# A change to a kernel

A Trainium2 kernel in Tile. Each change is traced through the code before it is run; then its result is given, and at the end why.

## The inputs

From the reference program:

~~~python
D_MODEL = 1024
BATCH = 1
SEQ = 1024
DEPTH = 1
DEC_BATCH = 8
DEC_SEQ = 1
PAST_LEN = 8192
PAGE_SIZE = 128
D_A = D_MODEL
CHUNK = 128
GW_A = 128
G_A = D_A // GW_A
D_B = D_MODEL
H_B = 16
BW_B = D_B // H_B
CONV_W = 4
C_RG = 8.0
EPS = 1e-6
SPLIT_SIZES = (D_A, D_A, D_A, D_B, D_B, D_MODEL, D_MODEL)
SPLIT_IDX = tuple(int(s) for s in np.cumsum(SPLIT_SIZES)[:-1])
D_IN = int(sum(SPLIT_SIZES))
kernel_name = "hybrid_gmlp_rglru_decoder_step"
_drawn_inputs = setup_inputs
def setup_inputs(seed: int = 0) -> dict:
    key = jax.random.key(seed)
    ks = jax.random.split(key, 24)
    f32 = jnp.float32
    n = lambda k, shape, s: jax.random.normal(k, shape, f32) * s
    a0 = jax.random.uniform(ks[19], (DEPTH, D_B), f32, 0.9, 0.999)
    p = a0 ** (1.0 / C_RG)
    lam = jnp.log(p) - jnp.log1p(-p)
    return {
        "x_prompt": n(ks[0], (BATCH, SEQ, D_MODEL), 1.0),
        "x_sample": n(ks[1], (DEC_BATCH, DEC_SEQ, D_MODEL), 1.0),
        "c_prompt": n(ks[2], (BATCH, D_MODEL), 1.0),
        "c_sample": n(ks[3], (DEC_BATCH, D_MODEL), 1.0),
        "state_rglru_h": n(ks[4], (DEPTH, DEC_BATCH, D_B), 0.5),
        "state_conv": n(ks[5], (DEPTH, DEC_BATCH, CONV_W - 1, D_B), 1.0),
        "w_ada": n(ks[6], (DEPTH, D_MODEL, 3 * D_MODEL), 0.5 * D_MODEL ** -0.5),
        "b_ada": n(ks[7], (DEPTH, 3 * D_MODEL), 0.01),
        "norm_g": 1.0 + n(ks[8], (DEPTH, D_MODEL), 0.05),
        "w_in": n(ks[9], (DEPTH, D_MODEL, D_IN), D_MODEL ** -0.5),
        "v_norm_g": 1.0 + n(ks[10], (DEPTH, D_A), 0.05),
        "w_s": n(ks[11], (DEPTH, G_A, CHUNK, CHUNK), CHUNK ** -0.5),
        "b_s": 1.0 + n(ks[12], (DEPTH, G_A, CHUNK), 0.1),
        "conv_w": n(ks[13], (DEPTH, CONV_W, D_B), CONV_W ** -0.5),
        "conv_b": n(ks[14], (DEPTH, D_B), 0.01),
        "w_rg_a": n(ks[15], (DEPTH, H_B, BW_B, BW_B), BW_B ** -0.5),
        "b_rg_a": n(ks[16], (DEPTH, D_B), 0.01),
        "w_rg_x": n(ks[17], (DEPTH, H_B, BW_B, BW_B), BW_B ** -0.5),
        "b_rg_x": n(ks[18], (DEPTH, D_B), 0.01),
        "lam": lam,
        "w_pa": n(ks[20], (DEPTH, D_A, D_MODEL), D_A ** -0.5),
        "w_pb": n(ks[21], (DEPTH, D_B, D_MODEL), D_B ** -0.5),
        "w_out": n(ks[22], (DEPTH, D_MODEL, D_MODEL), D_MODEL ** -0.5),
        "final_g": 1.0 + n(ks[23], (D_MODEL,), 0.05),
    }
def setup_inputs(seed=0):
    import zlib
    import numpy as np
    out = dict(_drawn_inputs(seed))
    spreads = {}
    factors = {'b_s': 4.782, 'b_rg_a': 31.678, 'b_rg_x': 8.0}
    for name, (base, spread) in spreads.items():
        noise = np.random.default_rng([zlib.crc32(name.encode()), seed]).standard_normal(out[name].shape)
        drawn = base * np.exp(spread * noise) if base else spread * noise
        out[name] = __import__('jax').numpy.asarray(drawn.astype(out[name].dtype))
    for name, factor in factors.items():
        out[name] = (out[name] * factor).astype(out[name].dtype)
    return out
~~~

## The kernel

This version passes the check below. Parts that the changes do not touch are left out, as marked.

~~~python
from contextlib import ExitStack
import concourse.bass as bass
import concourse.tile as tile
from concourse import mybir
from concourse.masks import make_identity
from concourse._compat import with_exitstack
F32 = mybir.dt.float32
F32R = mybir.dt.float32r
AF = mybir.ActivationFunctionType
ALU = mybir.AluOpType
P = 128
D = 1024
KT = D // P
NP = 1024
NS = 8
T = NP + NS
NT = NP // P
CH = T // 3
QW = T // 4
QP = NP // 4
HT = T // 2
HD = 512
NF = 2
EPS = 1e-6
C_RG = 8.0
NSLOT = 36
O_U, O_V, O_GA, O_XB, O_GB, O_ZA, O_ZB = (i * D for i in range(7))
V_SH, V_SC, V_NG, V_CB, V_BE, V_BO, V_LAM, V_CW, V_END = 0, 8, 16, 24, 32, 40, 48, 56, 88
class InOrder:
    def __init__(self, tc, eng, on):
        self.tc, self.eng, self.on = tc, eng, on
    def __getattr__(self, name):
        f = getattr(self.eng, name)
        def call(*args, **kwargs):
            ins = f(*args, **kwargs)
            if self.on[0]:
                self.last = self.tc.keep_in_program_order(ins).ins
            return ins
        return call
# ... lines 40 to 74 left out
):
    nc = tc.nc
    in_order = [False]
    V, A, TE = (InOrder(tc, e, in_order) for e in (nc.vector, nc.scalar, nc.tensor))
    G, S = (InOrder(tc, e, in_order) for e in (nc.gpsimd, nc.sync))
    const = ctx.enter_context(tc.tile_pool(name="const", bufs=1))
    slots = ctx.enter_context(tc.tile_pool(name="slots", bufs=NSLOT))
    sml = ctx.enter_context(tc.tile_pool(name="sml", bufs=2))
    psp = [None]
    drm = ctx.enter_context(tc.tile_pool(name="drm", bufs=1, space=bass.MemoryType.DRAM))
    win = w_in[0]
    wada = w_ada[0]
    def ctile(shape, name, dt=F32):
        return const.tile(shape, dt, tag=name, name=name)
    def slot(name, shape=None, dt=F32):
        t = slots.tile([P, T], dt, tag="s", name=name)
        if shape is None:
            return t[:, 0:T]
        n = 1
        for d in shape[1:]:
            n *= d
        v = t[:, 0:n]
        if len(shape) == 3:
            v = v.rearrange("p (a b) -> p a b", a=shape[1])
        elif len(shape) == 4:
            v = v.rearrange("p (a b c) -> p a b c", a=shape[1], b=shape[2])
        return v
    def bank(name):
        if pairs_of_banks[0]:
            return pair_bank(name)[:, 0, :]
        return psp[0].tile([P, HD], F32, tag="ps", name=name)
    def pair_bank(name):
        return psp[0].tile([P, 2, HD], F32, tag="pp", name=name)
# ... lines 108 to 111 left out
    def new_phase(bufs=8):
        phase.close()
        pairs_of_banks[0] = bufs == 4
        psp[0] = phase.enter_context(
            tc.tile_pool(
                name="psp", bufs=bufs, space=bass.MemoryType.PSUM, reuse_waits="tile"
            )
        )
        for pool, name in ((wst, "wst"), (aux, "aux")):
            pool[0] = phase.enter_context(tc.tile_pool(name=name, bufs=4, reuse_waits="tile"))
    new_phase()
    def half_tile(name):
        return aux[0].tile([P, HT], F32, tag="fk", name=name, bufs=5 if pairs_of_banks[0] else 3)
    def tok8(tt):
        return tt // 2 * QW + tt % 2 * P
    def tok(tt):
        return (tt % 4) // 2 * QW + tt % 2 * P
    def split(hi, lo, src, eng=None):
        A.activation(hi, src, AF.Copy)
        (eng or V).tensor_tensor(lo, src, hi.bitcast(F32), ALU.subtract)
    last_w = [None]
    def load_raw(name, shape, parts):
        raw = wst[0].tile(shape, F32, tag="raw", name=f"raw_{name}", bufs=4)
        for dst, src in parts(raw):
            last_w[0] = S.dma_start(out=dst, in_=src).ins
        return raw
    def load_split(name, shape, parts):
        raw = load_raw(name, shape, parts)
        hi = wst[0].tile(shape, F32R, tag="wf", name=f"hi_{name}", bufs=4)
        lo = wst[0].tile(shape, F32R, tag="wf", name=f"lo_{name}", bufs=4)
        split(hi[:], lo[:], raw[:])
        return hi, lo
    def load_w(name, w2d, col):
        return load_split(
            name,
            [P, KT, P],
            lambda r: [(r[:], w2d[:, col : col + P].rearrange("(k p) n -> p k n", p=P))],
        )
# ... lines 150 to 168 left out
    def warm(n):
        for _ in range(n):
            TE.matmul(wup[:, 0:P], ident, ident, start=True, stop=True)
    pre_act = ctile([P, 2], "pre_act")
    A.activation(pre_act, nhalf, AF.Silu)
    def inv_rms(name, ss, rows, n, rs=None):
        ms = sml.tile([P, 8], F32, tag="ms", name=f"ms_{name}", bufs=4)
        if rs is None:
            rs = sml.tile([P, 8], F32, tag="rs", name=f"rs_{name}", bufs=4)
        V.tensor_scalar(ms[:rows, :n], ss, 1.0 / D, EPS, ALU.mult, ALU.add)
        G.tensor_tensor(
            rs[:rows, :n], ms[:rows, :n], nhalf[:rows, 0:1].broadcast_to([rows, n]), ALU.pow
        )
        return rs[:rows, :n]
    crow = sml.tile([72, P], F32, tag="rows", name="crow", bufs=4)
    nc.sync.dma_start(out=crow[0:64, :], in_=c_sample.rearrange("b (k p) -> (b k) p", p=P))
    nc.sync.dma_start(out=crow[64:72, :], in_=c_prompt.rearrange("b (k p) -> (b k) p", p=P))
    def ada_parts(kt, half):
        rows = wada[half * HD : (half + 1) * HD]
        return lambda r: [
            (
                r[:, :, j * P : (j + 1) * P],
                rows[:, j * D + kt * P : j * D + (kt + 1) * P].rearrange("(k p) n -> p k n", p=P),
            )
            for j in range(2)
        ]
    def ada_raw(kt):
        out = []
        for q in range(2):
            if kt < 8:
                raw = slot(f"raw_ada{kt}_{q}", [P, 4, 2 * P])
            else:
                raw = wst[0].tile([P, 4, 2 * P], F32, tag="raw", name=f"raw_ada{kt}_{q}", bufs=4)
            for dst, src in ada_parts(kt, q)(raw):
                last_w[0] = nc.sync.dma_start(out=dst, in_=src).ins
            out.append(raw)
        return out
    adas = {}
    def ada_hi(kt, q):
        hi = wst[0].tile([P, 4, 2 * P], F32R, tag="wf", name=f"hi_ada{kt}_{q}", bufs=4)
        A.activation(hi[:], adar[kt][q][:], AF.Copy)
        adas[kt, q] = [hi]
    def ada_lo(kt, q):
        lo = wst[0].tile([P, 4, 2 * P], F32R, tag="wf", name=f"lo_ada{kt}_{q}", bufs=4)
        V.tensor_tensor(lo[:], adar[kt][q][:], adas[kt, q][0][:].bitcast(F32), ALU.subtract)
        adas[kt, q].append(lo)
    def ada_split(kt, q):
        ada_hi(kt, q)
        ada_lo(kt, q)
# ... lines 218 to 230 left out
    def x_src(tt):
        return x_prompt[0, tt * P : (tt + 1) * P, :] if tt < NT else x_sample[:, 0, :]
    xts = {}
    def x_load(tt):
        if tt in (6, 7):
            xt = aux[0].tile([P, D], F32, tag="x", name=f"x{tt}", bufs=2)
        else:
            xt = slot(f"x{tt}", [P, D])[0 : P if tt < NT else NS]
        xts[tt] = xt
        if tt in (6, 7):
            with tc.issue_after(last_w[0]):
                last_w[0] = nc.sync.dma_start(out=xt, in_=x_src(tt)).ins
        else:
            last_w[0] = nc.sync.dma_start(out=xt, in_=x_src(tt)).ins
    xrs = {}
    def x_sq(tt):
        rows = P if tt < NT else NS
        ss = xrs[tt] = sml.tile([P, 1], F32, tag="ssx", name=f"ssx{tt}", bufs=4)[:rows]
        A.activation(junk[:rows], xts[tt], AF.Square, accum_out=ss)
    def x_ms(tt):
        xrs[tt] = inv_rms(f"x{tt}", xrs[tt], P if tt < NT else NS, 1)
    def x_rms(tt):
        x_sq(tt)
        x_ms(tt)
    def x_scale(tt, eng):
        eng.tensor_scalar(xts[tt], xts[tt], xrs[tt], None, ALU.mult)
    vec = ctile([P, V_END], "vec")
    def vec_load(eng, parts):
        a = parts[0][0]
        e = parts[-1][0] + parts[-1][1].shape[0] // P
        vrow = sml.tile([e - a, P], F32, tag="rows", name=f"vrow{a}", bufs=4)
# ... lines 262 to 282 left out
    def vec_fin(vrow, a, e):
        ps = bank(f"vec{a}")
        TE.transpose(ps[:, 0 : e - a], vrow, ident[0 : e - a, 0 : e - a])
        A.activation(vec[:, a:e], ps[:, 0 : e - a], AF.Copy)
# ... lines 287 to 290 left out
    def wv_raw(kt):
        raw = wvr[kt] = wst[0].tile([P, 2, HD], F32, tag="raw", name=f"raw_wv{kt}", bufs=4)
        for half in range(2):
            c0 = O_V + half * HD
            last_w[0] = nc.sync.dma_start(
                out=raw[:, half], in_=win[kt * P : (kt + 1) * P, c0 : c0 + HD]
            ).ins
# ... lines 298 to 320 left out
    def ada_full(kt, q):
        if q == 0:
            adaps[kt] = bank(f"ada{kt}")
        for k in range(4):
            TE.matmul(
                adaps[kt][0:9, 0 : 2 * P],
                scf[:, 4 * q + k, 0:9],
                adar[kt][q][:, k, :],
                start=(q == 0 and k == 0),
                stop=(q == 1 and k == 3),
            )
    ats = {}
    def ada_at(kt):
        ps = adaps[kt]
        at = ats[kt] = sml.tile([9, 2, P], F32, tag="at", name=f"at{kt}", bufs=1)
        atv = at[:].rearrange("p j n -> p (j n)")
        if kt < NF:
            A.activation(atv, ps[0:9, 0 : 2 * P], AF.Copy)
        else:
            A.activation(atv, ps[32:41, 0 : 2 * P], AF.Copy)
            V.tensor_tensor(atv, ps[0:9, 0 : 2 * P], atv, ALU.add)
    def ada_ss(kt):
        ps, at = adaps[kt], ats[kt]
# ... lines 344 to 356 left out
    def make_ht(kt, t0, n):
        ps = bank(f"ht{kt}_{t0}")
        for j in range(n):
            TE.transpose(ps[:, j * P : (j + 1) * P], xts[t0 + j][:, kt * P : (kt + 1) * P], ident)
        return ps, kt, t0, n
    def h_tile(kt, half):
        if (kt, half) not in h:
            h[kt, half] = slots.tile([P, 2, HT], F32R, tag="s", name=f"h{kt}_{half}")
        return h[kt, half]
    def runs(t0, n):
        if n == 4 and t0 % 4 == 0:
            return [(0, n)]
        out, a = [], t0
        while a < t0 + n:
            b = min(t0 + n, a // 2 * 2 + 2)
            out.append((a - t0, b - a))
            a = b
        return out
    def put_h(ps, kt, t0, n, mid=None, *args):
        a8, s8 = av[:, kt, 8:9], sv[:, kt, 8:9]
        hf = sml.tile([P, HD], F32, tag="hf", name=f"hf{kt}_{t0}", bufs=1)[:, 0 : n * P]
# ... lines 378 to 397 left out
    def make_h(kt, t0, n):
        put_h(*make_ht(kt, t0, n))
# ... lines 400 to 426 left out
    def wv_hi(kt, half):
        t = slot(f"wv{kt}_{half}", [P, 2, HD], F32R)
        wv[kt, half] = (t[:, 0], t[:, 1])
        return t[:, 0], wvr[kt][:, half]
    def wv_lo(kt, half):
        hi, lo = wv[kt, half]
        V.tensor_tensor(lo, wvr[kt][:, half], hi.bitcast(F32), ALU.subtract)
    def wv_split(kt, half):
        A.activation(*wv_hi(kt, half), AF.Copy)
        wv_lo(kt, half)
    def tok_mm(ps, xhl, whl, k, rows, c0, sl, passes=(0, 1, 2)):
        xh, xl = xhl
        wh, wl = whl
        for j in passes:
            a, b = ((xh, wh), (xh, wl), (xl, wh))[j]
            TE.matmul(
                ps[0:rows, 0 : sl.stop - sl.start],
                a[:, c0 : c0 + rows],
                b[:, sl],
                start=(k == 0 and j == 0),
                stop=(k == KT - 1 and j == 2),
            )
    def packed_mm(ps, pk, whl, k, sl):
        for j, b in enumerate(whl):
            TE.matmul(
                ps[0:41, 0 : sl.stop - sl.start],
                pk[:, k, 0:41],
                b[:, sl],
                start=(k == 0 and j == 0),
                stop=(k == KT - 1 and j == 1),
            )
    def unpack(dst, ps, n):
        A.activation(dst, ps[32 : 32 + n, :], AF.Copy)
        V.tensor_tensor(dst, ps[0:n, :], dst, ALU.add)
    h0s = slice(0, HD)
    vps = {}
    def v_mm(kt, tts, half):
        for tt in tts:
            if (tt, half) not in vps:
                vps[tt, half] = bank(f"v{tt}_{half}")
        for j in range(3):
            for tt in tts:
                ht = h[kt, tt // 4]
                hx = (ht[:, 0], ht[:, 1])
                tok_mm(vps[tt, half], hx, wv[kt, half], kt, P, tok(tt), h0s, (j,))
# ... lines 472 to 580 left out
    vd = drm.tile([NP, D], F32, tag="vd", name="vd")
    def v_evac(tt, half, ps, late=False):
        st = half_tile(f"vst{tt}_{half}")[:, 0:HD]
        with tc.high_priority(offset=400 if late else 0):
            V.tensor_copy(st, ps)
            A.activation(junk[:, 0:HD], ps, AF.Square, accum_out=ssv[:, tt, half : half + 1])
        nc.sync.dma_start(out=vd[tt * P : (tt + 1) * P, half * HD : (half + 1) * HD], in_=st)
    vsr = slot("vsr", [P, D])[0:NS]
    def v_tile(tt, half):
        ps = bank(f"v{tt}_{half}")
        for k in range(KT):
            if tt < NT:
                ht = h[k, tt // 4]
                tok_mm(ps, (ht[:, 0], ht[:, 1]), wv[k, half], k, P, tok(tt), h0s)
            else:
                packed_mm(ps, hsp, wv[k, half], k, h0s)
        if tt < NT:
            v_evac(tt, half, ps, True)
        else:
            unpack(vsr[:, half * HD : (half + 1) * HD], ps, NS)
    def ht3(k0):
        ps = bank(f"ht3_{k0}")
        for j in range(4):
            c0 = (k0 + j) * P
            TE.transpose(ps[:, j * P : (j + 1) * P], xts[3][:, c0 : c0 + P], ident)
        for j in range(4):
            put_h(ps[:, j * P : (j + 1) * P], k0 + j, 3, 1)
# ... lines 608 to 640 left out
    def softplus():
# ... lines 642 to 656 left out
        V.tensor_scalar(crg, l3, C_RG, None, ALU.mult)
        V.tensor_scalar(ncrg, l3, -C_RG, None, ALU.mult)
    softplus()
    for tt in (6, 7):
# ... lines 661 to 664 left out
    def spatial_consts():
        ones1 = sml.tile([9, 2, P], F32, tag="at", name="ones1", bufs=1)[0:1, 0]
        G.memset(ones1, 1.0)
        vgr = sml.tile([KT, P], F32, tag="rows", name="vgr", bufs=4)
        w0r = sml.tile([1, KT], F32, tag="w0r", name="w0r", bufs=1)
# ... lines 670 to 689 left out
    HF = {}
    def x_forms(kp):
        a11, a21 = h[kp, 0], h[kp, 1]
        a12, a22 = h[kp + 4, 0], h[kp + 4, 1]
        f1 = slots.tile([P, 2, HT], F32, tag="s", name=f"f1_{kp}")
        f2 = slots.tile([P, 2, HT], F32, tag="s", name=f"f2_{kp}")
        f3 = slots.tile([P, 2, HT], F32, tag="s", name=f"f3_{kp}")
# ... lines 697 to 700 left out
        def form(name, src):
            t = slots.tile([P, 2, HT], F32R, tag="s", name=f"{name}_{kp}")
            split(t[:, 0], t[:, 1], src)
            HF[name, kp] = t
        V.tensor_tensor(f3[:, 0], f1[:, 1], f2[:, 1], ALU.add)
        form("S1", f3[:, 0])
        V.tensor_tensor(f3[:, 1], f3[:, 0], f1[:, 0], ALU.subtract)
        form("S2", f3[:, 1])
        HF["A11", kp], HF["A12", kp], HF["A22", kp] = a11, a12, a22
        def third():
            V.tensor_tensor(f1[:, 1], f1[:, 0], f1[:, 1], ALU.subtract)
            form("S3", f1[:, 1])
        def fourth():
            V.tensor_tensor(f2[:, 0], f2[:, 0], f3[:, 1], ALU.subtract)
            form("S4", f2[:, 0])
        return third, fourth
    ya, yb, mg = [], [], []
    sbs, xbs, scan_out = {}, {}, {}
    conv_out = {}
    def spill(tag):
        return [drm.tile([P, T], F32, tag=f"{tag}{m}", name=f"{tag}{m}") for m in range(KT)]
    yad, ybd, zad, zbd, mbd = (spill(n) for n in ("yad", "ybd", "zad", "zbd", "mbd"))
    NSPLIT = 4
    ybs = [
        drm.tile([P, 2, 2, HT], F32, tag=f"ybs{i}", name=f"ybs{i}") for i in range(NSPLIT)
    ]
    ofm = ctile([P, 20, KT], "ofm")
    def q4(t):
        return t[:, 0:T].rearrange("p (q x) -> p q x", q=4)
    FORMS = ("p1", "p6", "p5", "p2", "p7", "p3", "p4")
    XOF = {"p1": "A11", "p6": "S2", "p5": "S1", "p2": "A12", "p7": "S3", "p3": "S4", "p4": "A22"}
# ... lines 732 to 741 left out
    OPENERS = (units[0], ("B", 1))
    wr, wfs = {}, {}
    def load_unit(u):
        kind, m = u
        out = []
        if kind in "CB":
            w2d = w_pa[0] if u == ("C", 1) else w_pb[0]
            for j in range(2):
                raw = wst[0].tile([P, 2, HD], F32, tag="raw", name=f"raw_{kind}{m}_{j}", bufs=4)
# ... lines 751 to 759 left out
        for j, off in enumerate(pairs[kind]):
            raw = wst[0].tile([P, 2, HD], F32, tag="raw", name=f"raw_{kind}{m}_{j}", bufs=4)
# ... lines 762 to 768 left out
    def sums(u, f):
# ... lines 770 to 772 left out
        if f == ("p4" if first else "p6"):
            t = wst[0].tile([P, 2, HD], F32, tag="wt", name=f"wt_{u[0]}{u[1]}", bufs=1)
            wr[u].append(t)
            eng.tensor_tensor(t[:, 0], ry[:, 0], rx[:, 0], ALU.subtract)
            eng.tensor_tensor(t[:, 1], ry[:, 1], t[:, 0], ALU.subtract)
            if first:
                t4 = half_tile("wt4")[:, 0:HD]
                wr[u].append(t4)
                eng.tensor_tensor(t4, rx[:, 1], t[:, 1], ALU.subtract)
        elif f == "p7":
            eng.tensor_tensor(ry[:, 0], ry[:, 1], ry[:, 0], ALU.subtract)
        elif f == "p4":
            t = wr[u][2]
            eng.tensor_tensor(t[:, 1], rx[:, 1], t[:, 1], ALU.subtract)
    def prep(u, f):
        rx, ry = wr[u][0:2]
        src = {
            "p1": lambda: rx[:, 0],
            "p2": lambda: rx[:, 1],
            "p3": lambda: ry[:, 1],
            "p7": lambda: ry[:, 0],
            "p5": lambda: wr[u][2][:, 0],
            "p6": lambda: wr[u][2][:, 1],
            "p4": lambda: wr[u][3] if u in OPENERS else wr[u][2][:, 1],
        }[f]()
        w = wst[0].tile([P, 2, HD], F32R, tag="wf", name=f"wf_{u[0]}{u[1]}{f}", bufs=3)
        split(w[:, 0], w[:, 1], src)
        wfs[u, f] = w
    def seven(u, f, ps, start):
        w = wfs.pop((u, f))
        for c in range(2):
            sl = slice(c * QW, (c + 1) * QW)
            n = 0
            for kp in range(4):
                x = (YF if u[0] == "B" else HF)[XOF[f], kp]
                ks = slice(kp * P, (kp + 1) * P)
                for a, b in ((0, 0), (0, 1), (1, 0)):
# ... lines 810 to 818 left out
    def h2(t):
        return t.rearrange("p (c x) -> p c x", c=2)
    FIRST = ("p1", "p4", "p2", "p6", "p5", "p7", "p3")
    stages = [
        (u, f)
        for u in units
        for f in ((None,) * 8 if u[0] == "C" else FIRST if u in OPENERS else FORMS)
    ]
    later = []
    side = {}
    def ahead(n, step):
        if n < len(stages) and stages[n][1]:
            step(*stages[n])
    def unit(n0, u, use):
# ... lines 833 to 838 left out
        def copy_out(key, src):
            t[key] = half_tile(f"{key}_{name}")
            A.activation(h2(t[key][:]), src, AF.Copy)
        def evac(f):
            if f == "p1":
                copy_out("s1", va)
            elif f == "p6":
                V.tensor_tensor(vb, vb, h2(t["s1"][:]), ALU.add)
                copy_out("u2", vb)
            elif f == "p5":
                copy_out("p5", vc)
            elif f == "p2":
                use("x", 0, va)
            elif f == "p7":
                V.tensor_tensor(h2(use("y", 1, t["p5"])), vb, h2(t["p5"][:]), ALU.add)
            elif f == "p3":
                V.tensor_tensor(h2(use("y", 0, t["u2"])), vc, h2(t["u2"][:]), ALU.add)
            elif first:
                copy_out("p4", vd_)
            else:
                use("x", 1, vb)
            if first and f == "p7":
                V.tensor_tensor(vb, vb, h2(t["p4"][:]), ALU.add)
                use("x", 1, vb)
        for j, f in enumerate(FIRST if first else FORMS):
            bank_of = {"p1": pa_, "p2": pa_, "p6": pb_, "p7": pb_, "p4": pd_, "p5": pc_, "p3": pc_}
            now = later[:]
            later.clear()
            seven(u, f, bank_of[f], f in ("p1", "p6", "p5") or (first and f == "p4"))
            for step in now:
                step()
            later.append(lambda f=f: evac(f))
            if n0 + j > 0:
                ahead(n0 + j + 2, prep)
# ... lines 873 to 875 left out
    def classical(n0, u, w, ys, use):
        ps = [pair_bank(f"{u[0]}{u[1]}_{q}") for q in range(4)]
        for j in range(8):
# ... lines 879 to 882 left out
            for k in range(4 * part, 4 * part + 4):
                xh, xl = ys(k, q % 2)
                ks = slice(k // 2 * P, k // 2 * P + P)
                for c in range(2):
                    sl = slice(c * QW, (c + 1) * QW)
                    for i, (a, b) in enumerate(((hi, xh), (hi, xl), (lo, xh))):
                        TE.matmul(
                            ps[q][:, c, 0:QW],
# ... lines 891 to 897 left out
            if part:
                later.append(lambda q=q: use(q // 2, q % 2, ps[q][:, :, 0:QW]))
            ahead(n0 + j + 2, prep)
            ahead(n0 + j + 4, sums)
# ... lines 902 to 905 left out
    def use_g(m):
        def use(which, half, src):
            sl = slice(half * HT, (half + 1) * HT)
            if which == "x":
                d = h2(t3s[m][:, sl])
                V.tensor_tensor(d, src, d, ALU.mult)
            else:
                if half == 1:
                    t1s[m] = slot(f"t1_{m}")
                return t1s[m][:, sl]
        return use
    def silu(t):
        A.activation(t, t, AF.Silu)
    def z_store(out, half, d):
        S.dma_start(out=out[:, half * HT : (half + 1) * HT], in_=d[:])
    def z_late(m, step):
        if step == 0:
            z_x(m, 0, zxs.pop(m))
            return
        for half, d in zys[m][step - 1 : step]:
            A.activation(d[:], d[:], AF.Sigmoid)
            later.append(lambda half=half, d=d: z_store(zbd[m], half, d))
    def use_z(m):
        zys[m] = []
        def use(which, half, src):
            if which == "y":
                zys[m].append((half, src))
                return src[:]
            if half == 0:
                zxs[m] = src
            else:
                z_x(m, 1, src)
        return use
    def z_x(m, half, src):
        d = half_tile(f"za{m}_{half}")
        A.activation(h2(d[:]), src, AF.Sigmoid)
        later.append(lambda: z_store(zad[m], half, d))
    def use_r(i):
        def use(which, half, src):
# ... lines 945 to 959 left out
            else:
                if half == 1:
                    scan_out[i, "g"] = slot(f"gr{i}")
                return scan_out[i, "g"][:, half * HT : (half + 1) * HT]
        return use
    vn = {}
    def v_load(g):
        vg = slot(f"vg{g}", [P, NT, P])
        S.dma_start(
            out=vg,
            in_=vd[:, g * P : (g + 1) * P].rearrange("(n p) c -> p n c", p=P),
        )
        wsr = aux[0].tile([P, 3, P], F32, tag="c1", name=f"wsr{g}", bufs=2)
        S.dma_start(out=wsr[:, 0], in_=w_s[0, g])
        for j in (1, 2):
            S.dma_start(out=wsr[:, j], in_=b_s[0, g].partition_broadcast(P))
        vn[g] = {"v": vg, "w": wsr}
    def v_mask(g):
        wsr = vn[g]["w"]
        G.affine_select(
            out=wsr[:, 0],
            in_=wsr[:, 0],
            pattern=[[-1, P]],
            compare_op=ALU.is_ge,
            fill=0.0,
            base=0,
            channel_multiplier=1,
        )
    def v_scale(g):
        vg = vn[g]["v"]
        vf = vg
        V.tensor_tensor(
            vf,
            vf,
            rsv[:].rearrange("p (j o) -> p j o", o=1).broadcast_to([P, NT, P]),
            ALU.mult,
        )
    def v_hi(g):
        vnh = slot(f"vnh{g}", [P, NT, P], F32R)
        A.activation(vnh, vn[g]["v"], AF.Copy)
        vn[g]["h"] = vnh
    def v_lo(g):
        vg, vnh = vn[g]["v"], vn[g]["h"]
        vnl = vn[g]["l"] = slot(f"vnl{g}", [P, NT, P], F32R)
        V.tensor_tensor(vnl, vg, vnh.bitcast(F32), ALU.subtract)
    def v_wst(g):
        wsr = vn[g]["w"]
        ps = pair_bank(f"wst{g}")
        TE.transpose(ps[:, 0, 0:P], wsr[:, 0], ident)
        def fin():
            wsb = aux[0].tile([P, 2, P], F32R, tag="c2", name=f"wsb{g}", bufs=1)
            split(wsb[:, 0], wsb[:, 1], ps[:, 0, 0:P])
            vn[g]["b"] = wsb
        later.append(fin)
    def sp_mm(g, pr):
# ... lines 1015 to 1042 left out
        later.append(fin)
    def y_a(g):
        V.tensor_tensor(t3s[g][:], t3s[g][:], t1s[g][:], ALU.mult)
        later.append(lambda: S.dma_start(out=yad[g], in_=t3s[g]))
    def col(off, i):
        return vec[:, off + i : off + i + 1]
# ... lines 1049 to 1052 left out
    def load_rgconsts():
        strow = sml.tile([64, P], F32, tag="rows", name="strow", bufs=4)
        srow = [sml.tile([96, P], F32, tag="rows", name=f"srow{j}", bufs=4) for j in range(2)]
        scv = state_conv[0].rearrange("b w (k p) -> (b w k) p", p=P)
        with tc.issue_after(last_w[0]):
            nc.sync.dma_start(
                out=strow, in_=state_rglru_h[0].rearrange("b (k p) -> (b k) p", p=P)
            )
            for j in range(2):
                nc.sync.dma_start(out=srow[j], in_=scv[j * 96 : (j + 1) * 96, :])
            nc.sync.dma_start(out=conv_sample[0, :, 0:2, :], in_=state_conv[0, :, 1:3, :])
        rgrows.extend([strow, srow])
    def rg_transposes():
        strow, srow = rgrows
        pss = consts_pair[:, 1]
        TE.transpose(pss[:, 0:64], strow, ident[0:64, 0:64])
        for j in range(2):
            TE.transpose(pss[:, 64 + 96 * j : 160 + 96 * j], srow[j], ident[0:96, 0:96])
# ... lines 1071 to 1074 left out
        def taps(off):
            return (
                vec[:, off : off + KT].rearrange("p (k o) -> p k o", o=1).broadcast_to([P, KT, NS])
            )
# ... lines 1079 to 1085 left out
    def load_rg(i):
        t = rgw[i] = aux[0].tile([P, 4, 64], F32, tag="c1", name=f"rgw{i}", bufs=2)
        for wr_, order in ((w_rg_a, (0, 3)), (w_rg_x, (1, 2))):
            for hd, c in enumerate(order):
                for r in (0, 64):
                    S.dma_start(out=t[r : r + 64, c, :], in_=wr_[0, 2 * i + hd])
    def rg_split(i):
        bdt = aux[0].tile([P, 2, 2 * P], F32R, tag="c3", name=f"bdt{i}", bufs=1)
        split(bdt[:, 0], bdt[:, 1], rgw[i][:].rearrange("p c j -> p (c j)"))
        rgw[i] = [bdt[:, j].rearrange("p (g n) -> p g n", g=2) for j in range(2)]
    def conv(i, half, taps):
        if half == 0 and taps[0] == 0:
            conv_out[i] = [slot(f"xc{i}")]
        xx, xc = xbs[i], conv_out[i][0]
        c0 = half * HD
        d = xc[:, c0 : c0 + HD]
        for k in taps:
            x = xx[:, c0 + k : c0 + k + HD]
            if k == 0:
                A.activation(d, x, AF.Identity, bias=col(V_CB, i), scale=col(V_CW, i))
            else:
                V.scalar_tensor_tensor(d, x, col(V_CW + 8 * k, i), d, ALU.mult, ALU.add)
    def conv_s(i):
        xx, xc = xbs[i], conv_out[i][0]
        V.scalar_tensor_tensor(
            xc[:, NP:T], ofm[:, 12:20, i], col(V_CW + 24, i), pre[:, i, :], ALU.mult, ALU.add
        )
        V.tensor_copy(ofm[:, 1:4, i], xx[:, NP : NP + 3])
    def conv_split(i, hd):
        xc = conv_out[i][0]
        xt = slot(f"x{'eo'[hd]}{i}", dt=F32R)
        conv_out[i].append(xt)
        r, q = (slice(0, 64), slice(64, P))[:: 1 - 2 * hd]
        A.activation(xt[r], xc[r], AF.Copy)
        V.tensor_tensor(xt[q], xc[r], xt[r].bitcast(F32), ALU.subtract)
    gates = {}
    def gate(i, hd, c):
# ... lines 1123 to 1126 left out
        for b in range(2):
            c0 = (2 * c + b) * QW
            for j, wb in enumerate(rgw[i]):
                TE.matmul(
                    ps[:, b, 0:QW],
# ... lines 1132 to 1136 left out
        def fin():
            to = slice(64 * hd, 64 * hd + 64)
            for g in range(2):
                rows = slice(64 * (g ^ hd), 64 * (g ^ hd) + 64)
                A.activation(
                    h2(gates[i][g][to, c * HT : (c + 1) * HT]),
                    ps[rows, :, 0:QW],
                    AF.Sigmoid,
                    bias=vec[rows, (V_BE, V_BO)[hd] + i : (V_BE, V_BO)[hd] + i + 1],
                )
        later.append(fin)
    def chain(i, step):
        xc = conv_out[i][0]
        r, ig = gates[i]
        if step == "tanh":
            scan_out[i] = slot(f"th{i}")
            A.activation(scan_out[i], r, AF.Tanh, scale=crg[:, i : i + 1])
            return
        th = scan_out[i]
        if step == "in":
            V.tensor_tensor(ig[:], ig[:], xc[:], ALU.mult)
        elif step == "exp":
            A.activation(r, r, AF.Exp, scale=ncrg[:, i : i + 1])
        elif step == "sq":
            sq = scan_out[i, "sq"] = slot(f"sq{i}")
            A.activation(sq, r, AF.Square)
        elif step == "mul":
            sq = scan_out[i, "sq"]
            V.scalar_tensor_tensor(th[:], sq[:], 1.0, th[:], ALU.add, ALU.mult)
        elif step == "sqrt":
            A.activation(th, th, AF.Sqrt)
        elif step == "gin":
            V.tensor_tensor(ig[:], th[:], ig[:], ALU.mult)
        elif step == "scan":
            V.tensor_tensor_scan(th[:, 0:NP], r[:, 0:NP], ig[:, 0:NP], 0.0, ALU.mult, ALU.add)
        elif step == "end":
            V.tensor_tensor(th[:, NP:T], r[:, NP:T], h0v[:, i, :], ALU.mult)
            V.tensor_tensor(th[:, NP:T], th[:, NP:T], ig[:, NP:T], ALU.add)
            V.tensor_copy(ofm[:, 0:1, i], th[:, NP - 1 : NP])
            V.tensor_copy(ofm[:, 4:12, i], th[:, NP:T])
    def y_rnn(i):
        gr, th = scan_out[i, "g"], scan_out[i]
        g4 = q4(gr)
        V.tensor_tensor(
            g4[:, :, 0:QP], g4[:, :, 0:QP], th[:, 0:NP].rearrange("p (q x) -> p q x", q=4), ALU.mult
        )
        V.tensor_tensor(
            g4[:, :, QP:QW], g4[:, :, QP:QW], th[:, NP:T].rearrange("p (q x) -> p q x", q=4), ALU.mult
        )
        if i < KT - 1:
            later.append(lambda: S.dma_start(out=ybd[i], in_=gr))
    def y_hi(i):
        A.activation(scan_out[i][:].bitcast(F32R), scan_out[i, "g"], AF.Copy)
        S.dma_start(out=ybs[i][:, :, 0, :], in_=h2(scan_out[i][:]))
    def y_lo(i):
        gr = scan_out[i, "g"]
        V.tensor_tensor(scan_out[i][:], gr, scan_out[i], ALU.subtract)
        S.dma_start(out=ybs[i][:, :, 1, :], in_=h2(scan_out[i][:]))
    YA, YF, yraw, ysum = {}, {}, {}, {}
    def ya_tile(k, half):
        t = YA[k, half] = slots.tile([P, 2, HT], F32R, tag="s", name=f"yp{k}_{half}")
        if k % 2 == 0 and half == 0:
            YF["A11", k // 2] = t
        elif k % 2:
            YF[("A12", "A22")[half], k // 2] = t
        return t
    def yb_parts(k):
        for half in range(2):
            G.dma_start(out=ya_tile(k, half), in_=ybs[k][:, half])
    def yb_raw(k):
        yraw[k] = slot(f"ybr{k}")
        S.dma_start(out=yraw[k], in_=ybd[k])
    def yb_split(k):
        for half in range(2):
            t = ya_tile(k, half)
            split(t[:, 0], t[:, 1], yraw[k][:, half * HT : (half + 1) * HT])
    def y_sums(kp, step=None):
        x, y = yraw[2 * kp], yraw[2 * kp + 1]
        x0, x1, y0, y1 = x[:, 0:HT], x[:, HT:T], y[:, 0:HT], y[:, HT:T]
        todo = (
            (y1, x1, y1, ALU.add),
            (x1, x0, x1, ALU.subtract),
            (x0, y1, x0, ALU.subtract),
            (y0, y0, x0, ALU.subtract),
        )
        for args in todo if step is None else todo[step : step + 1]:
            V.tensor_tensor(*args)
    ysd = [[drm.tile([P, T], F32, tag=f"ysd{p}{j}", name=f"ysd{p}{j}") for j in range(2)] for p in range(3)]
    def y_early(kp, step):
        if step == 0:
            yb_raw(2 * kp)
            yraw[2 * kp + 1] = scan_out[2 * kp + 1, "g"]
        elif step < 5:
            y_sums(kp, step - 1)
        else:
            for j in range(2):
                S.dma_start(out=ysd[kp][j], in_=yraw.pop(2 * kp + j))
    def y_late(kp):
        for j in range(2):
            t = ysum[2 * kp + j] = slot(f"ysr{2 * kp + j}")
            S.dma_start(out=t, in_=ysd[kp][j])
    def y_form(kp, name):
        x, y = ysum[2 * kp], ysum[2 * kp + 1]
        src = {"S1": y[:, HT:T], "S2": x[:, 0:HT], "S3": x[:, HT:T], "S4": y[:, 0:HT]}[name]
        t = YF[name, kp] = slots.tile([P, 2, HT], F32R, tag="s", name=f"y{name}_{kp}")
        split(t[:, 0], t[:, 1], src)
    sbt = {}
    def sb_load(m, halves_):
        if halves_:
            for half in range(2):
                t = sbt[m, half] = half_tile(f"sb{m}_{half}")[:]
                S.dma_start(out=t, in_=zbd[m][:, half * HT : (half + 1) * HT])
            return
        t = slot(f"sb{m}")
        S.dma_start(out=t, in_=zbd[m])
        for half in range(2):
            sbt[m, half] = t[:, half * HT : (half + 1) * HT]
    def pb_put(m, half, src):
        d = sbt[m, half]
        V.tensor_tensor(h2(d), src, h2(d), ALU.mult)
        later.append(lambda: S.dma_start(out=mbd[m][:, half * HT : (half + 1) * HT], in_=d))
    def use_b(u):
        def use(which, half, src):
            if which == "x":
                pb_put(2 * u, half, src)
                return None
            later.append(lambda: pb_put(2 * u + 1, half, h2(src[:])))
            return src[:]
        return use
    def do_states(_, w):
        pso = [bank(f"pso{j}") for j in range(2)]
        orow = [sml.tile([96, P], F32, tag="rows", name=f"orow{j}", bufs=4) for j in range(2)]
        ofv = ofm[:].rearrange("p q k -> p (q k)")
        for j, (a, n) in enumerate(((0, 96), (96, 64))):
            TE.transpose(pso[j][0:n, 0:P], ofv[:, a : a + n], ident)
            A.activation(orow[j][0:n, :], pso[j][0:n, 0:P], AF.Copy)
# ... lines 1273 to 1285 left out
    def do_gate(k, w):
        if k == 0:
            pg.extend((bank("pg0"), bank("pg1")))
        for j, wj in enumerate(w):
            for half in range(2):
                TE.matmul(
# ... lines 1292 to 1297 left out
        if k == KT - 1:
            gsm = gts["s"] = slot("gsm", [P, D])[0:9]
            gbc = gts["p"] = slot("gbc", [P, D])
            grow = drm.tile([1, D], F32, tag="grow", name="grow")
# ... lines 1302 to 1308 left out
    def y_load(name, src, out, k):
        yr = slot(f"{name}r{k}")
        S.dma_start(out=yr, in_=src[k])
        out.append(yr)
    def y_split(name, out, k):
        yh, yl = slot(f"{name}h{k}", dt=F32R), slot(f"{name}l{k}", dt=F32R)
        split(yh, yl, out[k])
        out[k] = (yh, yl)
    pat = {}
    def pa_load(m):
        sa, mb = slot(f"sa{m}"), slot(f"mb{m}")
        S.dma_start(out=sa, in_=zad[m])
        S.dma_start(out=mb, in_=mbd[m])
        pat[m] = sa, mb
        mg.append((slot(f"mgh{m}", dt=F32R), slot(f"mgl{m}", dt=F32R)))
# ... lines 1324 to 1353 left out
    wsrc = {"pa": (w_pa[0], 0)}
    todo = list(ops)
    loaded = []
    ready = {}
    def fetch_load():
        if not todo:
            return
        kind, i = todo.pop(0)
        if kind == "gate":
            raw = load_raw(
                f"gate{i}", [P, D], lambda r: [(r[:], wada[i * P : (i + 1) * P, 2 * D : 3 * D])]
            )
        else:
            w2d, off = wsrc[kind]
            raw = load_raw(
                f"{kind}{i}",
                [P, KT, P],
                lambda r: [
                    (r[:], w2d[:, i * P : (i + 1) * P].rearrange("(k p) n -> p k n", p=P))
                ],
            )
        loaded.append((kind, i, raw))
    def fetch_split():
        if not loaded:
            return
        kind, i, raw = loaded.pop(0)
        if kind == "gate":
            hi, lo = (slot(f"gw{i}_{j}", [P, D], F32R) for j in range(2))
        elif i == 2:
            hi, lo = (slot(f"pa{i}_{j}", [P, KT, P], F32R) for j in range(2))
        else:
            hi, lo = (
                wst[0].tile([P, KT, P], F32R, tag="wf", name=f"{kind}{i}_{j}", bufs=4) for j in range(2)
# ... lines 1387 to 1390 left out
    new_phase(bufs=4)
    load_unit(units[0])
    for kp in range(3):
        for step in x_forms(kp):
# ... lines 1395 to 1399 left out
    v_tile(3, 1)
    for t, step in enumerate(x_forms(3)):
        side.setdefault(1 + t, []).append(step)
    consts_pair = pair_bank("consts")
    spatial_consts()
    do_rgconsts()
    ssv1 = ctile([P, NT], "ssv1")
    V.tensor_tensor(ssv1, ssv[:, :, 0], ssv[:, :, 1], ALU.add)
    rsv = ctile([P, NT], "rsv")
    inv_rms("v", ssv1[:], P, NT, rsv)
    G.tensor_tensor(vgb, vsr, vgb, ALU.mult)
    nc.sync.dma_start(out=chunk_v_sample[0, :, 0, :], in_=vgb)
    load_rg(0)
    def do(f, *args):
        return lambda: f(*args)
    def at(t, f, *args):
        side.setdefault(t, []).append(do(f, *args))
    def silu_of(tiles, k):
        silu(tiles[k] if tiles is t1s else tiles[k, "g"])
    EARLY = (27, 28, 29, 30, 31)
    def recurrent(i):
        n = pos["R", i]
        at(n + 5, conv, i, 0, (0, 1))
        at(n + 6, conv, i, 0, (2, 3))
        at(n + 6, rg_split, i)
        at(n + 7, conv, i, 1, (0, 1, 2))
        at(n + 8, conv, i, 1, (3,))
        at(n + 8, conv_s, i)
        at(n + 8, conv_split, i, 0)
        at(n + 10, gate, i, 0, 0)
        at(n + 9, conv_split, i, 1)
        at(n + 11, gate, i, 0, 1)
        at(n + 12, gate, i, 1, 0)
        at(n + 13, gate, i, 1, 1)
        last = i + 1 == KT
        at(n + 15 + 4 * last, silu_of, scan_out, i)
        if i > 0:
            at(n + 15 + 4 * last, silu_of, t1s, i - 1)
            if not last:
                at(n + 17, y_a, i - 1)
        steps = ("tanh", "in", "exp", "sq", "mul", "sqrt", "gin", "scan", "end")
        last = i + 1 == KT
        when = (14, 15, 15, 16, 17, 17, 18, 19, 20) if last else (14, 15, 16, 17, 18, 18, 19, 20, 22)
        for t, step in zip(when, steps):
            at(n + t, chain, i, step)
        at(n + 23 - 2 * last, y_rnn, i)
        if i < NSPLIT:
            at(n + 24, y_hi, i)
            at(n + 25, y_lo, i)
        if i in (1, 3, 5):
            at(n + 24, y_early, i // 2, 0)
            for step, t in enumerate(EARLY):
                at(n + t, y_early, i // 2, 1 + step)
        if i + 1 < KT:
            at(n + 9, load_rg, i + 1)
    def spatial(g, n):
        at(n - 9, v_load, g)
        at(n - 7, v_mask, g)
        at(n - 7, v_wst, g)
        at(n - 7, v_scale, g)
        at(n - 6, v_hi, g)
        at(n - 5, v_lo, g)
        at(n - 3, sp_mm, g, 0)
        at(n - 2, sp_mm, g, 1)
    for i in range(KT):
        recurrent(i)
        spatial(i, pos["G", i] + 5 * (i + 1 == KT))
        for step in range(3):
            at(pos["Z", i] + 5 + step, z_late, i, step)
    cw = {}
    def w_split(u, j):
        hi, lo = (slot(f"w{u[0]}{u[1]}_{j}_{p}", [P, 2, HD], F32R) for p in range(2))
        split(hi, lo, wr[u][j][:])
        cw.setdefault(u, []).append((hi, lo))
    c = pos["C", 0]
    for k in range(NSPLIT):
        at(c - 6 + k // 2, yb_parts, k)
    at(c - 4, yb_raw, 4)
    at(c - 4, yb_raw, 5)
    at(c - 3, yb_raw, 6)
    at(c - 3, w_split, ("C", 0), 0)
    at(c - 2, w_split, ("C", 0), 1)
    at(c - 1, yb_split, 4)
    at(c, yb_split, 5)
    at(c, yraw.__setitem__, 7, None)
    side[c][-1] = lambda: yraw.__setitem__(7, scan_out[KT - 1, "g"])
    at(c + 1, yb_split, 6)
    at(c + 2, yb_split, 7)
    at(c, y_a, KT - 2)
    at(c + 1, silu_of, t1s, KT - 1)
    at(c + 3, y_a, KT - 1)
    at(c - 1, y_late, 0)
    at(c, y_late, 1)
    at(c + 2, y_late, 2)
    at(c + 9, y_sums, 3)
    at(c + 9, lambda: ysum.update({k: yraw[k] for k in (6, 7)}))
    for kp, t in ((0, 2), (1, 4), (2, 6), (3, 9)):
        for name, t in (("S2", t), ("S1", t + 1), ("S3", t + 1 + kp % 2), ("S4", t + 2)):
            at(c + t, y_form, kp, name)
    for m in range(2):
        at(c + 2, sb_load, m, True)
    for m in range(2, KT):
        at(pos["B", m // 2] + 0, sb_load, m, False)
    d = pos["C", 1]
    for k, (a, b) in enumerate(
        ((-9, -7), (-8, -6), (-6, -4), (-5, -3), (-4, -2), (-3, -1), (-2, 0), (-1, 1))
    ):
        at(d + a, y_load, "ya", yad, ya, k)
        at(d + b, y_split, "ya", ya, k)
    at(d - 2, w_split, ("C", 1), 0)
    at(d - 1, w_split, ("C", 1), 1)
    for m in range(2):
        at(d + 2, pa_load, m)
    at(d + 2, fetch_load)
    at(d + 5, fetch_split)
    users = {"R": use_r, "Z": use_z, "G": use_g, "B": use_b}
    for n, u in enumerate(units):
        if n == 0:
            in_order[0] = True
        if n + 1 < len(units):
            load_unit(units[n + 1])
        if u == ("C", 0):
            classical(
                pos[u],
                u,
                cw[u],
                lambda k, half: (YA[k, half][:, 0], YA[k, half][:, 1]),
                lambda j, half, src: pb_put(j, half, src),
            )
        elif u == ("C", 1):
            classical(
                pos[u],
                u,
                cw[u],
                lambda k, half: [y[:, half * HT : (half + 1) * HT] for y in ya[k]],
                lambda j, half, src: pa_put(j, half, src),
            )
        else:
            unit(pos[u], u, users[u[0]](u[1]))
    for step in later:
# ... lines 1540 to 1544 left out
    def wo_load(k):
        raw = load_raw(f"wo{k}", [P, D], lambda r: [(r[:], w_out[0][k * P : (k + 1) * P, :])])
        hi, lo = slot(f"woh{k}", [P, D], F32R), slot(f"wol{k}", [P, D], F32R)
        split(hi[:], lo[:], raw[:])
        wo[k] = (hi, lo)
    acts = {"pa": do_pa, "gate": do_gate}
    for kind, i in ops:
# ... lines 1552 to 1554 left out
        if (kind, i) == ("pa", 3):
            do_states(0, None)
        if (kind, i) == ("pa", KT - 1):
            for k in range(2):
                wo_load(k)
        acts[kind](i, ready.pop((kind, i), None))
    gbc, gsm = gts["p"], gts["s"]
    for k in range(2, KT):
# ... lines 1563 to 1566 left out
    def y_dst(tt):
        return y_prompt[0, tt * P : (tt + 1) * P, :] if tt < NT else y_sample[:, 0, :]
    def halves(step):
        return [slice(c, c + step) for c in range(0, D, step)]
    xr, ssq = {}, {}
    def residual(tt, ps, sl, n):
        rows = P if tt < NT else NS
        if tt not in xr:
            xr[tt] = aux[0].tile([P, D], F32, tag="xr", name=f"xr{tt}", bufs=3)[0:rows]
            with tc.issue_after(last_w[0]):
                nc.sync.dma_start(out=xr[tt], in_=x_src(tt))
            ssq[tt] = sml.tile([P, 4], F32, tag="sso", name=f"sso{tt}", bufs=4)
# ... lines 1579 to 1590 left out
        if n == 0:
            V.tensor_scalar(ss[:, 3:4], ss[:, 0:1], D * EPS, None, ALU.add)
        if sl.stop < D:
            if n > 0:
                V.tensor_tensor(ss[:, 3:4], ss[:, 3:4], ss[:, n : n + 1], ALU.add)
        else:
            ms = sml.tile([P, 1], F32, tag="ms", name=f"ms_o{tt}", bufs=4)[0:rows]
            rs = sml.tile([P, 1], F32, tag="rs", name=f"rs_o{tt}", bufs=4)[0:rows]
# ... lines 1599 to 1602 left out
    def finish(tt):
        rs = ssq[tt]
        c = 640
        V.tensor_scalar(xr[tt][:, 0:c], xr[tt][:, 0:c], rs, None, ALU.mult)
        A.activation(xr[tt][:, c:D], xr[tt][:, c:D], AF.Copy, scale=rs)
        for sl in (slice(0, c), slice(c, D)) if tt < NT else (slice(0, D),):
            nc.sync.dma_start(out=y_dst(tt)[:, sl], in_=xr[tt][:, sl])
# ... lines 1610 to 1635 left out
_INS = [
# ... lines 1637 to 1640 left out
_OUTS = [
# ... lines 1642 to 1644 left out
def kernel(**inputs):
# ... lines 1646 to 1648 left out
    nc = bacc.Bacc("TRN2", target_bir_lowering=False, num_devices=1)
    arrays, args = {}, []
    for name in _INS:
        a = np.ascontiguousarray(inputs[name])
        arrays[f"in_{name}_dram"] = a
        args.append(
            nc.dram_tensor(
# ... lines 1656 to 1658 left out
    for i, shape in enumerate(_OUTS):
        args.append(nc.dram_tensor(f"out_{i}_dram", shape, F32, kind="ExternalOutput").ap())
    with tile.TileContext(nc) as tc:
        tile_hybrid_step(tc, *args)
    r = run_bass_kernel_spmd(nc, [arrays], core_ids=[0])
    return tuple(r.results[0][f"out_{i}_dram"] for i in range(len(_OUTS)))
~~~

## The check

Each version is built for the chip and then run in the instruction-level simulator with its race detector on. The run must end, and the outputs must be finite and agree with the reference within bounds. A version can fail by a data race, a semaphore race, a deadlock, NaN or inf, wrong values, a read of memory that it has not written, or a refusal by the build. The simulator fills memory that was never written with NaN and refuses most reads of bytes that still belong to an earlier tile. Tile gives a tile its slot at its first write; tiles of one tag take their slots in the order in which the code first writes them, while other ready work may be reordered; a deadlock over slots is found when the kernel is built.

## Change 1, to the kernel above

~~~diff
--- before.py
+++ after.py
@@ -1416,7 +1416,7 @@
         side.setdefault(t, []).append(do(f, *args))
     def silu_of(tiles, k):
         silu(tiles[k] if tiles is t1s else tiles[k, "g"])
-    EARLY = (27, 28, 29, 30, 31)
+    EARLY = (33, 34, 35, 36, 37)
     def recurrent(i):
         n = pos["R", i]
         at(n + 5, conv, i, 0, (0, 1))
@@ -1447,7 +1447,7 @@
             at(n + 24, y_hi, i)
             at(n + 25, y_lo, i)
         if i in (1, 3, 5):
-            at(n + 24, y_early, i // 2, 0)
+            at(n + 31, y_early, i // 2, 0)
             for step, t in enumerate(EARLY):
                 at(n + t, y_early, i // 2, 1 + step)
         if i + 1 < KT:
~~~

### Trace

1. The diff in order.
 - `EARLY` goes from (27..31) to (33..37). These are the offsets from `pos["R", i]` for `y_early` steps 1 to 5: four `y_sums` on V, then two stores to `ysd`.
 - `y_early` step 0, for i in (1, 3, 5), goes from n+24 to n+31. It loads `ybr{2kp}` (tag "s") from `ybd[2kp]` and aliases `yraw[2kp+1]` to `gr{i}` (tag "s"). No shape, semaphore or PSUM tile changes.

2. Data order. Does `yb_raw(2kp)` still follow the writer of `ybd[2kp]`? `y_rnn(2kp)` appends its store at its own n+23, one unit round before i's, so moving the load later is harmless. Do the sums overwrite `gr{i}` before its readers finish? `y_rnn` (n+23), its deferred store (n+24), and `y_hi`/`y_lo` (n+24, n+25, i < 4) all precede n+33. This closes, with more room than before.

3. Consumers. `y_late(2)` reads `ysd[2]` at c+2. `yraw.pop(4)` and `pop(5)` must precede `yb_raw(4)` at c-4. For i=5, two whole rounds of R, G and Z units (seven stages each) follow, so n+37 lies before c-4. The side lists are keyed by absolute stage. No wrong value arises here.

4. Slots. `NSLOT = 36`. `HF` keeps A11, A12, A22 and S1..S4 for four kp: 28 slots, read by every R, Z and G unit. Eight remain for work. Which live ranges share those eight? The unit list is left out, so it is inferred from the printed offsets. `spatial` starts at G-9, so G0 cannot be at stage 7. `silu_of(t1s, i-1)` at R_i+15 fits G_{i-1} at R_i+7, giving the round R_i, G_{i-1} and a Z unit, of 21 stages. The order R, Z, G would keep t1 and t3 for 14 stages more; even without the early pair its stage 9 would hold t3, t1, gr, xc, xe, xo, vg, vnh, vnl, nine tiles in eight slots, in code that passes.

5. Live ranges with s counted from R_{i+1}, i odd.
 - Tiles of i+1: xb 4-8, gr from 5, xc 5-15, xe 8-11, xo 9-13, r and ig from 11 (first written by `gate`'s `fin`), th from 14.
 - Spatial of g=i: vnh 1-5, vnl 2-5, t3 about 5-18, t1 12-17.
 - Left from i, from s=5 on: `gr{i}` and `ybr`.
 - Before the change, step 0 is at s=3 and the stores at s=10. At s=5: gr{i}, ybr, vnh, vnl, t3, xb, gr, xc = 8, exactly full. At s=11, with both gone: t3, gr, xc, xe, xo, r, ig = 7.

6. After the change, `ybr` comes at s=10 and both go at s=16.
 - s=10: gr{i}, ybr, t3, gr, xc, xe, xo = 7.
 - s=11: r makes 8, ig makes 9. One too many.
 - s=12: xe out, t1 in: gr{i}, ybr, t3, t1, gr, xc, xo, r, ig = 9.
 - s=14: xo out, th in: 9 again.

7. Can reordering rescue it? At s=11, ig waits for a slot. The next release in the code is xe, after `gate(i, 0, 1)` on TensorE. That gate also needs PSUM: `bufs == 4` pairs, three apparently taken by the running unit (pa, pb, pc), the fourth by `gate(i, 0, 0)`, whose release needs the very `fin` that writes ig. That closes a cycle, though the allocation lines of `gate` and `unit` are left out.

8. Independently of that pair: at s=12 the set needs t1 as a ninth tile. xo is read until `gate(i, 1, 1)` at s=13, xc until chain "in" at s=15, and t3 and t1 until `y_a` at s=17; `gr{i}` and `ybr` go only after the s=16 stores. `in_order[0] = True` fixes each engine's order from unit 0. Delayed V or A work holds back PSUM evacuation and `split` of the next weights, so TensorE cannot run on to the releasing stages. A stage of slack might absorb one excess, but the excess lasts from s=11 to s=15.

9. Other places. `ysd`, `ybd` and `ybs` are DRAM tiles with their own tags. The sums use the same legal V operands as before. Shortening `ybr` to seven stages helps only s=3..9, where the pool already fitted.

10. Weighing: data order and values hold. The one fault is slot demand of 37 against 36 in the middle of the round after R1, R3 and R5, with the releases behind the waiting writes. The forecast is a slot deadlock found when the kernel is built; the reservation is that the unit list and the `gate` allocations are inferred.

Verdict before the run: it deadlocks (chance of passing: 14 in 100).

### Result

The version deadlocked.

~~~text
DeadlockException: Deadlock detected!
Tile t1_1_3591 (needed by I-3592, InstTensorTensor from kernel.py::35) is waiting for a slot of tag 's' of pool 'slots' (bufs=36); all of that tag's slots are held by S1_0_1421, S1_1_1444, S1_2_1467, S1_3_1533, S2_0_1425, S2_1_1448, S2_2_1471, S2_3_1537, S3_0_1429, S3_1_1452, S3_2_1475, S3_3_1651, S4_0_1433, S4_1_1456, S4_2_1479, S4_3_1684, gr1_2542, gr2_3317, h0_0_177, h1_0_242, h2_0_346, h3_0_411, h4_0_493, h4_1_913, h5_0_578, h5_1_935, h6_0_663, h6_1_978, h7_0_734, h7_1_1000, ig2_3523, r2_3522, t3_1_3319, xc2_3335, xo2_3479, ybr0_3520.
If the tiles on a line above must be live at the same time, raise bufs= for their tag or give some of them another tag.
  line 1661, in kernel: with tile.TileContext(nc) as tc:
~~~

## Why change 1 failed

Another version passed the same check. Against the failing version (the hunks that bear on the fault; one other is left out):

~~~diff
--- before.py
+++ after.py
@@ -1210,33 +1210,15 @@
         for half in range(2):
             t = ya_tile(k, half)
             split(t[:, 0], t[:, 1], yraw[k][:, half * HT : (half + 1) * HT])
-    def y_sums(kp, step=None):
+    def y_sums(kp):
         x, y = yraw[2 * kp], yraw[2 * kp + 1]
         x0, x1, y0, y1 = x[:, 0:HT], x[:, HT:T], y[:, 0:HT], y[:, HT:T]
-        todo = (
-            (y1, x1, y1, ALU.add),
-            (x1, x0, x1, ALU.subtract),
-            (x0, y1, x0, ALU.subtract),
-            (y0, y0, x0, ALU.subtract),
-        )
-        for args in todo if step is None else todo[step : step + 1]:
-            V.tensor_tensor(*args)
-    ysd = [[drm.tile([P, T], F32, tag=f"ysd{p}{j}", name=f"ysd{p}{j}") for j in range(2)] for p in range(3)]
-    def y_early(kp, step):
-        if step == 0:
-            yb_raw(2 * kp)
-            yraw[2 * kp + 1] = scan_out[2 * kp + 1, "g"]
-        elif step < 5:
-            y_sums(kp, step - 1)
-        else:
-            for j in range(2):
-                S.dma_start(out=ysd[kp][j], in_=yraw.pop(2 * kp + j))
-    def y_late(kp):
-        for j in range(2):
-            t = ysum[2 * kp + j] = slot(f"ysr{2 * kp + j}")
-            S.dma_start(out=t, in_=ysd[kp][j])
+        V.tensor_tensor(y1, x1, y1, ALU.add)
+        V.tensor_tensor(x1, x0, x1, ALU.subtract)
+        V.tensor_tensor(x0, y1, x0, ALU.subtract)
+        V.tensor_tensor(y0, y0, x0, ALU.subtract)
     def y_form(kp, name):
-        x, y = ysum[2 * kp], ysum[2 * kp + 1]
+        x, y = yraw[2 * kp], yraw[2 * kp + 1]
         src = {"S1": y[:, HT:T], "S2": x[:, 0:HT], "S3": x[:, HT:T], "S4": y[:, 0:HT]}[name]
         t = YF[name, kp] = slots.tile([P, 2, HT], F32R, tag="s", name=f"y{name}_{kp}")
         split(t[:, 0], t[:, 1], src)
@@ -1416,7 +1398,6 @@
         side.setdefault(t, []).append(do(f, *args))
     def silu_of(tiles, k):
         silu(tiles[k] if tiles is t1s else tiles[k, "g"])
-    EARLY = (33, 34, 35, 36, 37)
     def recurrent(i):
         n = pos["R", i]
         at(n + 5, conv, i, 0, (0, 1))
@@ -1446,10 +1427,6 @@
         if i < NSPLIT:
             at(n + 24, y_hi, i)
             at(n + 25, y_lo, i)
-        if i in (1, 3, 5):
-            at(n + 31, y_early, i // 2, 0)
-            for step, t in enumerate(EARLY):
-                at(n + t, y_early, i // 2, 1 + step)
         if i + 1 < KT:
             at(n + 9, load_rg, i + 1)
     def spatial(g, n):
@@ -1487,15 +1464,29 @@
     at(c + 2, yb_split, 7)
     at(c, y_a, KT - 2)
     at(c + 1, silu_of, t1s, KT - 1)
-    at(c + 3, y_a, KT - 1)
-    at(c - 1, y_late, 0)
-    at(c, y_late, 1)
-    at(c + 2, y_late, 2)
-    at(c + 9, y_sums, 3)
-    at(c + 9, lambda: ysum.update({k: yraw[k] for k in (6, 7)}))
-    for kp, t in ((0, 2), (1, 4), (2, 6), (3, 9)):
-        for name, t in (("S2", t), ("S1", t + 1), ("S3", t + 1 + kp % 2), ("S4", t + 2)):
-            at(c + t, y_form, kp, name)
+    at(c + 13, y_a, KT - 1)
+    at(c - 1, yb_raw, 0)
+    at(c - 1, yb_raw, 1)
+    at(c, yb_raw, 2)
+    at(c, yb_raw, 3)
+    plan = {
+        2: (("sum", 0),),
+        3: (("S2", 0), ("sum", 1)),
+        4: (("S2", 1),),
+        6: (("sum", 2),),
+        7: (("S2", 2),),
+        8: (("sum", 3), ("S2", 3)),
+        9: (("S1", 0), ("S1", 1)),
+        10: (("S1", 2), ("S1", 3)),
+        11: (("S3", 0), ("S3", 1), ("S3", 2), ("S3", 3)),
+        12: (("S4", 0), ("S4", 1), ("S4", 2), ("S4", 3)),
+    }
+    for t, steps in plan.items():
+        for name, kp in steps:
+            if name == "sum":
+                at(c + t, y_sums, kp)
+            else:
+                at(c + t, y_form, kp, name)
     for m in range(2):
         at(c + 2, sb_load, m, True)
     for m in range(2, KT):
~~~

The rule comes from the message: `t1_1_3591` needs a slot of tag 's' with `bufs=36`, and all 36 are held. The holders are 16 forms (`S1` to `S4`, four each), 12 `h` tiles, and eight others: `gr1`, `gr2`, `ig2`, `r2`, `t3_1`, `xc2`, `xo2`, `ybr0`.

Counted from R2, `at(n + 31, y_early, i // 2, 0)` and `EARLY = (33, 34, 35, 36, 37)` for i = 1 hold `ybr0` from stage 10 to 16, and `gr1` up to 16. The waiting InstTensorTensor is, by its tile, G1's `p7` evacuation through `use_g`, at stage 12. `xo2` is read until `gate` at 13, `xc2` until `chain` "in" at 15, and the last `y_sums` step comes at 15 before the stores at 16. `in_order` keeps that V step behind the blocked V write; the stalled evacuations likely hold TensorE back from the last gate too.

Offsets 24 and 27 to 31 protected the passing kernel: both tiles left at stage 10, before `r2` and `ig2`.

The repair deletes `y_early` and its `at` calls. `y_rnn` queues the store of `gr1`, `y_lo` reads it last at `n + 25` (stage 4 of R2), and rows 0 to 3 are read back from `ybd` only near C0. That cures the overlap; it does not silence the check.

On a chip. The build stops while the instructions are being ordered, so no program exists and nothing reaches a chip.

The trace in hindsight. The forecast was right. Steps 5, 6 and 8 decided it: the nine tiles that step 6 lists for stage 12, with t1 as step 8's ninth, are exactly the message's eight working tiles plus `t1_1`.

Step 7 is false where it says of `ig` "That closes a cycle": `ig2_3523` and `r2_3522` both hold slots and no `xe2` does, so `xe2` was released and the first excess was `t1`, as step 8 held independently. Step 6's "ig makes 9. One too many" likewise did not stop the build.

The unit order in step 4 and the PSUM pairs in step 7 rested on left-out lines; `t1_1` meeting R2's tiles fits the inferred order R, G, Z. The stop came in the round after R1; the rounds after R3 and R5 were not reached.

To carry over. When a change moves side work later in a software pipeline, list by name the tiles of the shared tag alive at each stage of the new window, and check whether their last reads stand behind the write that needs the next slot on an in-order engine.
